# A change to a kernel

A Trainium2 kernel in Tile. Each change is traced through the code before it is run; then its result is given, and at the end why.

## The inputs

From the reference program:

~~~python
D_MODEL = 1024
BATCH = 1
SEQ = 1024
DEPTH = 1
HEAD_DIM = 64
MIX_WIDTH = D_MODEL
N_FOX_HEADS = MIX_WIDTH // (2 * HEAD_DIM)
N_SWA_HEADS = MIX_WIDTH // (2 * HEAD_DIM)
N_SWA_KV_HEADS = 2
SWA_GROUP = N_SWA_HEADS // N_SWA_KV_HEADS
WINDOW = 128
Q_BLOCK = 128
ROPE_THETA = 10000.0
N_MEM = 256
N_XATTN_HEADS = 4
XATTN_HEAD_DIM = D_MODEL // N_XATTN_HEADS
N_GROUPS = 4
EXPERTS_PER_GROUP = 8
N_EXPERTS = N_GROUPS * EXPERTS_PER_GROUP
TOP_K_IN_GROUP = 2
D_EXPERT = 512
ROW_BLOCK = 128
LN_EPS = 1e-5
FOX_W = N_FOX_HEADS * HEAD_DIM
SWA_Q_W = N_SWA_HEADS * HEAD_DIM
SWA_KV_W = N_SWA_KV_HEADS * HEAD_DIM
IN_SIZES = (FOX_W, FOX_W, FOX_W, N_FOX_HEADS, SWA_Q_W, SWA_KV_W, SWA_KV_W)
IN_PROJ_W = sum(IN_SIZES)
kernel_name = 'hybrid_fox_swa_sink_hmoe_deepnorm'
~~~

The reference program's inputs, by name, type and shape:

~~~text
x: float32 [1, 1024, 1024]
mem: float32 [1, 256, 1024]
positions: int32 [1, 1024]
w_in: float32 [1, 1024, 2312]
b_forget: float32 [1, 8]
sinks: float32 [1, 8]
w_mix_out: float32 [1, 1024, 1024]
ln_mix_g: float32 [1, 1024]
ln_mix_b: float32 [1, 1024]
w_xq: float32 [1, 1024, 1024]
w_xkv: float32 [1, 1024, 2048]
w_xout: float32 [1, 1024, 1024]
ln_x_g: float32 [1, 1024]
ln_x_b: float32 [1, 1024]
w_route_group: float32 [1, 1024, 4]
b_route_group: float32 [1, 4]
w_route_expert: float32 [1, 4, 1024, 8]
b_route_expert: float32 [1, 4, 8]
w_exp_gate: float32 [1, 32, 1024, 512]
w_exp_up: float32 [1, 32, 1024, 512]
w_exp_down: float32 [1, 32, 512, 1024]
ln_ffn_g: float32 [1, 1024]
ln_ffn_b: float32 [1, 1024]
~~~

## The kernel

This version passes the check below. Parts that the changes do not touch are left out, as marked.

~~~python
import math
from contextlib import ExitStack
import numpy as np
import concourse.bass as bass
import concourse.tile as tile
from concourse import mybir
from concourse._compat import with_exitstack
F32 = mybir.dt.float32
F32R = mybir.dt.float32r
BF16 = mybir.dt.bfloat16
I32 = mybir.dt.int32
U32 = mybir.dt.uint32
AF = mybir.ActivationFunctionType
OP = mybir.AluOpType
AX = mybir.AxisListType
P = 128
T = 1024
NT = T // P
D = 1024
ND = D // P
NEXP = 32
DE = 512
NEG = -1.0e30
ALPHA = 2.0 ** 0.25
EPS = 1e-5
GSC = 2.0 / ALPHA
SLOTS_A = 19
SLOTS = 27
CAPE = 1024
# ... lines 30 to 41 left out
def layer(ctx, tc, xT, x, memT, pos, wqk, wv, wf, wsq, wskv, b_forget, sinks, w_out, g1, b1,
          wxkv, wxqT, wxo, g2, b2, gb2, wr, br, wgu, wd, g3, b3, invf, out, dbg=None):
    nc = tc.nc
    consts = ctx.enter_context(tc.tile_pool(name="consts", bufs=1))
    sm = ctx.enter_context(tc.tile_pool(name="small", bufs=2))
    dr = ctx.enter_context(tc.tile_pool(name="dr", bufs=1, space=bass.MemoryType.DRAM))
    pools = ExitStack()
    ps = pools.enter_context(tc.tile_pool(name="ps", bufs=1, space=bass.MemoryType.PSUM))
    psS = pools.enter_context(tc.tile_pool(name="psS", bufs=1, space=bass.MemoryType.PSUM))
    blk = ExitStack()
    s4p = ctx.enter_context(tc.tile_pool(name="s4", bufs=SLOTS))
    r0p = ctx.enter_context(tc.tile_pool(name="r0p", bufs=NR))
# ... lines 54 to 59 left out
    def s4(name, shape=(P, 1024), dt=F32):
        if name in LOWS:
            nlow[name] = nlow.get(name, 0) + 1
            if nlow[name] <= NR:
                return r0p.tile(list(shape), dt, tag="r0", name=name)
        if name in LONG:
            return s4a.tile(list(shape), dt, tag="s4a", name=name)
        return s4p.tile(list(shape), dt, tag="s4", name=name)
    def pw1(name, shape=(P, 512), dt=F32):
        return ps.tile(list(shape), dt, tag="w", name=name, bufs=4)
    def pS(name, shape=(P, 1024)):
        return psS.tile(list(shape), F32, tag="S", name=name, bufs=2)
# ... lines 72 to 80 left out
    class Stream:
        def __init__(self, name, srcs, shape, ahead=2):
            self.name, self.srcs, self.shape, self.ahead = name, srcs, list(shape), ahead
            self.raw, self.hl = {}, {}
            self.nl = self.ns = 0
        def load(self, n):
            while self.nl < min(n, len(self.srcs)):
                r = s4(self.name + "r", self.shape)
# ... lines 89 to 91 left out
        def split(self, n):
            self.load(n)
            while self.ns < min(n, len(self.srcs)):
                hi, lo = s4(self.name + "h", self.shape, F32R), s4(self.name + "l", self.shape, F32R)
# ... lines 96 to 98 left out
        def get(self, i, pre=1):
            self.split(i + 1)
            self.load(i + 1 + self.ahead)
# ... lines 102 to 111 left out
    def drain(g):
        for _ in g:
            pass
    def bcast(name, src, pool=None, n=D, q=None):
        v_ = s4(name, (P, n)) if pool is None else pool.tile([P, n], F32, name=name)
        (q or nc.gpsimd).dma_start(v_, bass.AP(tensor=src.tensor, offset=src.offset, ap=[[0, P], [1, n]]))
        return v_
    oT_d = dr.tile([NT, P, ND, P], F32, name="oT_d")
    h1_d = dr.tile([T, D], F32, name="h1_d")
    h2_d = dr.tile([T, D], F32, name="h2_d")
    c_d = dr.tile([8, T], F32, name="c_d")
    y_d = dr.tile([2 * T, D], F32, name="y_d")
    xr, kvr = [], []
    wf_sb = consts.tile([P, ND, 32], F32, name="wf_sb")
    nc.vector.memset(wf_sb, 0.0)
    for k in range(ND):
# ... lines 128 to 132 left out
        if k == 0:
            for a in range(2):
                nc.sync.dma_start(r[:, 512 * a:512 * a + 512], xT[0][:, 512 * a:512 * a + 512])
                ks = slice(a, 1 + 3 * a)
# ... lines 137 to 142 left out
    bf_sb = bcast("bf_sb", b_forget, consts, 8)
    jp = s4("jp", (P, P), I32)
    nc.gpsimd.iota(jp, pattern=[[1, P]], base=0, channel_multiplier=-1)
    identF = consts.tile([P, P], F32, name="identF")
    nc.vector.tensor_scalar(identF, jp, 0.0, None, op0=OP.is_equal)
    identR = consts.tile([P, P], F32R, name="identR")
    nc.vector.tensor_copy(identR, identF)
    identB = consts.tile([P, P], BF16, name="identB")
    nc.vector.tensor_copy(identB, identF)
    low = consts.tile([P, P], BF16, name="low")
    nc.vector.tensor_scalar(low, jp, 0.0, None, op0=OP.is_gt)
    onesB = consts.tile([P, P], BF16, name="onesB")
    nc.vector.memset(onesB, 1.0)
    upto = consts.tile([P, P], F32, name="upto")
    nc.vector.tensor_scalar(upto, jp, 0.0, None, op0=OP.is_ge)
    onesF = consts.tile([P, P], F32, name="onesF")
    nc.vector.memset(onesF, 1.0)
    causal = consts.tile([P, P], BF16, name="causal")
    nc.vector.tensor_scalar(causal, jp, 0.0, -NEG, op0=OP.is_gt, op1=OP.mult)
    sel = consts.tile([P, 8], F32, name="sel")
# ... lines 163 to 174 left out
    ME = [Stream("mem", [memT[a] for a in range(2)], (P, 4, 256))
          for _ in range(2)]
# ... lines 177 to 179 left out
    pi = consts.tile([P, NT], I32, name="pi")
    nc.gpsimd.dma_start(pi, pos)
    iv = consts.tile([P, 32], F32, name="iv")
    nc.gpsimd.dma_start(iv, bass.AP(tensor=invf.tensor, offset=invf.offset, ap=[[0, P], [1, 32]]))
    sinkB = consts.tile([P, 8], F32, name="sinkB")
    nc.gpsimd.dma_start(sinkB, bass.AP(tensor=sinks.tensor, offset=sinks.offset, ap=[[0, P], [1, 8]]))
    nsink = consts.tile([P, 8], F32, name="nsink")
    pf_ = consts.tile([P, NT], F32, name="pf_")
    def rotary():
# ... lines 189 to 198 left out
        nc.vector.tensor_scalar(kk, ang, 1.0 / (2 * math.pi), magic, op0=OP.mult, op1=OP.add)
        nc.vector.tensor_scalar(kk, kk, magic, None, op0=OP.subtract)
        nc.vector.scalar_tensor_tensor(rr, kk, -c1, ang, op0=OP.mult, op1=OP.add)
        nc.vector.scalar_tensor_tensor(rr, kk, -c2_, rr, op0=OP.mult, op1=OP.add)
        nc.vector.scalar_tensor_tensor(rr, kk, -c3, rr, op0=OP.mult, op1=OP.add)
# ... lines 204 to 209 left out
        nc.vector.tensor_scalar(cosT, kk, -2.0, 1.0, op0=OP.mult, op1=OP.add)
# ... lines 211 to 219 left out
    KV = [pS("pkv", (P, 4, 256)) for _ in range(2)]
    pf = [pw1("pf") for _ in range(2)]
    xh, xl, wk_h, wk_l = [], [], [], []
    for k in range(ND):
# ... lines 224 to 230 left out
        if k == 0:
            for a in range(2):
                c, ks = slice(512 * a, 512 * a + 512), slice(a, 1 + 3 * a)
# ... lines 234 to 239 left out
        for t in range(NT):
            ts = slice(t * P, t * P + P)
# ... lines 242 to 250 left out
        if k >= 4:
            SQ.load(k - 3)
# ... lines 253 to 256 left out
    WV.load(2)
    KH = [s4("KH", dt=F32R) for _ in range(2)]
    KL = [s4("KL", dt=F32R) for _ in range(2)]
    Vs = s4("Vs", (P, NT, P))
    def rope_(o, z, n, t):
# ... lines 262 to 264 left out
        cb = cosT[:, t, None, :].to_broadcast([P, 2 * n, 32])
        sb = sinT[:, t, None, :].to_broadcast([P, n, 32])
        nc.vector.tensor_mul(o.rearrange("p (h d) -> p h d", d=32), z.rearrange("p (h d) -> p h d", d=32), cb)
# ... lines 268 to 271 left out
    def k_rope(b):
        src = KV[b]
        tl = slice(4 * b, 4 * b + 4)
# ... lines 275 to 277 left out
        cb, sb = [m[:, tl, None, :].to_broadcast([P, 4, 2, 32]) for m in (cosT, sinT)]
        for a in range(2):
            za = src[:, :, 0:128].rearrange("p t (h a d) -> p t h a d", a=2, d=32)[:, :, :, a]
            nc.vector.tensor_mul(kt[:, :, :, a], za, cb)
# ... lines 282 to 284 left out
        nk = [s4("nk", (P, 4, 2, 2, 64), F32R) for _ in range(2)]
# ... lines 286 to 291 left out
    def k_flip(b, nk):
        ts = slice(4 * b * P, (4 * b + 4) * P)
# ... lines 294 to 305 left out
    def q_proj(t):
        pz = pw1("pz")
        ts = slice(t * P, t * P + P)
# ... lines 309 to 332 left out
    def v_proj(half, t):
# ... lines 334 to 336 left out
        ts = slice(t * P, t * P + P)
# ... lines 338 to 342 left out
    def swa_main():
        st = {}
        def score(t, g):
            if g == 0:
                q_flip(t)
            keys = slice(max(t - 1, 0) * P, max(t - 1, 0) * P + 256)
# ... lines 349 to 355 left out
        def soft1(t, g):
            S = st[t, g]
            m_ = sm.tile([P, 4], F32, name="m_")
            for j in range(4):
                nc.vector.tensor_tensor_reduce(S[:, j], S[:, j], maskW if t else mask0, scale=1.0, scalar=-3.0e38,
                                               op0=OP.add, op1=OP.max, accum_out=m_[:, j:j + 1])
            nc.vector.scalar_tensor_tensor(m_, m_, -1.0, nsink[:, 4 * g:4 * g + 4], op0=OP.mult, op1=OP.min)
            es = sm.tile([P, 4], F32, name="es")
            nc.vector.tensor_sub(es, m_, nsink[:, 4 * g:4 * g + 4])
            nc.scalar.activation(es, es, AF.Exp)
            l_ = sm.tile([P, 4], F32, name="l_")
# ... lines 367 to 389 left out
        def value(t):
# ... lines 391 to 396 left out
            o_ = sm.tile([P, 4, P], F32, name="osw", tag="o2k")
            nc.scalar.activation(o_.rearrange("p a b -> p (a b)"), av, AF.Copy)
            nc.gpsimd.dma_start(oT_d[t][:, 4:8, :], o_)
# ... lines 400 to 423 left out
    def fill1():
# ... lines 425 to 429 left out
        QK.load(2)
# ... lines 431 to 437 left out
    def forget(g):
# ... lines 439 to 444 left out
        z, e_, u, ln, d_, lf, pre = [fg[:, a] for a in range(7)]
# ... lines 446 to 448 left out
        nc.vector.tensor_scalar(u, e_, 1.0, None, op0=OP.add)
        nc.scalar.activation(ln, u, AF.Ln)
        nc.vector.tensor_scalar(d_, u, -1.0, None, op0=OP.add)
# ... lines 452 to 454 left out
        nc.vector.tensor_sub(ln, ln, d_)
        nc.vector.scalar_tensor_tensor(lf, z, 0.0, ln, op0=OP.min, op1=OP.subtract)
# ... lines 457 to 459 left out
        fox_c.extend((lf, pre))
    fox_c = []
    def run_sums():
# ... lines 463 to 466 left out
        cs1 = sm.tile([P, 8 * NT], F32, name="cs1")
# ... lines 468 to 470 left out
        cs2 = sm.tile([8 * NT, P], F32, name="cs2")
        nc.vector.tensor_copy(cs2, pt)
        nc.gpsimd.dma_start(c_d.rearrange("h (t p) -> (h t) p", p=P), cs2)
    def fox_proj(p, res):
        QS = []
        hi, lo = QK.get(2 * p)
        for n in range(2):
            pq = pw1("pq")
            c = slice(n * 512, n * 512 + 512)
# ... lines 480 to 483 left out
            for h in range(2):
                r0, o0 = 64 * h, 64 * (1 - h)
                nc.scalar.activation(qs[r0:r0 + 64, h], pq[r0:r0 + 64], AF.Copy, scale=-0.125)
                nc.vector.scalar_tensor_tensor(qs[o0:o0 + 64, h], pq[r0:r0 + 64], -0.125,
                                               f(qs[r0:r0 + 64, h]), op0=OP.mult, op1=OP.subtract)
            QS.append(qs)
        KS = [s4("KS", (P, T), F32R) for _ in range(2)]
        K2 = s4("K2", (P, T), F32R)
        hi, lo = QK.get(2 * p + 1)
        for n in range(2):
            pq = pw1("pk2")
            c = slice(n * 512, n * 512 + 512)
# ... lines 496 to 498 left out
            for h in range(2):
                r0, o0 = 64 * h, 64 * (1 - h)
                nc.scalar.activation(KS[h][r0:r0 + 64, c], pq[r0:r0 + 64], AF.Copy)
                nc.scalar.activation(KS[h][o0:o0 + 64, c], pq[r0:r0 + 64], AF.Copy)
                nc.vector.tensor_sub(K2[r0:r0 + 64, c], pq[r0:r0 + 64], f(KS[h][r0:r0 + 64, c]))
        CB = [bcast("cB", c_d[2 * p + h, :]) for h in range(2)]
        res.append((QS, KS, K2, CB))
    def fox_main(p, QS, KS, K2, CB, scale):
        st, PT = {}, {}
        def score(i, h):
            n = (i + 1) * P
            qc = slice((i % 4) * P, (i % 4) * P + P)
            r0 = 64 * h
            S = pS("S")
            q = QS[i // 4]
            for c0 in range(0, n, 512):
                w = max(min(512, n - c0), 256)
                cs = slice(c0, c0 + w)
                last = c0 + 512 >= n
                mm(S[:, cs], q[:, h, qc], KS[h][:, cs], start=True, stop=False, skip_group_check=True)
                mm(S[:, cs], q[r0:r0 + 64, h, qc], K2[r0:r0 + 64, cs], start=False, stop=not last,
                   skip_group_check=True)
                if last:
                    mm(S[:, i * P:n], identB, causal, start=False, stop=True, skip_group_check=True)
            m_ = sm.tile([P, 1], F32, name="fm")
            nc.vector.tensor_tensor_reduce(S[:, 0:n], S[:, 0:n], CB[h][:, 0:n], scale=1.0, scalar=3.0e38,
                                           op0=OP.add, op1=OP.min, accum_out=m_)
            p_ = s4("Pf")
            l_ = sm.tile([P, 1], F32, name="fl")
# ... lines 528 to 534 left out
        def flip(i, h):
            p_, _ = st.pop((i, h))
# ... lines 537 to 550 left out
        def value(i2):
# ... lines 552 to 562 left out
            o_ = sm.tile([P, 2, P], F32, name="ofx", tag="o2k")
            nc.scalar.activation(o_.rearrange("p a b -> p (a b)"), av, AF.Copy)
            nc.gpsimd.dma_start(oT_d[2 * i2:2 * i2 + 2, :, p, :].rearrange("t p c -> p t c"), o_)
# ... lines 566 to 600 left out
    for p in range(4):
        if p < 3:
            fl = fox_proj(p + 1, res)
        else:
            ME[0].load(2)
            WK.load(2)
# ... lines 607 to 610 left out
    nhalf = consts.tile([P, 1], F32, name="nhalf")
    nc.vector.memset(nhalf, -0.5)
    def norm1(y, res_, o):
        nc.vector.scalar_tensor_tensor(o, res_, ALPHA, y, op0=OP.mult, op1=OP.add)
        st6 = sm.tile([P, 2, 6], F32, name="st6")
        for a in range(2):
            nc.vector.bn_stats(st6[:, a], o[:, a * 512:a * 512 + 512])
        mv = sm.tile([P, 2], F32, name="mv")
        nc.vector.bn_aggr(mv, st6)
        rs = sm.tile([P, 1], F32, name="rs")
        nc.gpsimd.tensor_scalar(rs, mv[:, 1:2], EPS, None, op0=OP.add)
        nc.gpsimd.tensor_tensor(rs, rs, nhalf, op=OP.pow)
        return mv, rs
    def norm2(t_, mv, rs, g, b, o):
        nc.vector.scalar_tensor_tensor(t_, t_, mv[:, 0:1], g, op0=OP.subtract, op1=OP.mult)
        nc.vector.scalar_tensor_tensor(o, t_, rs, b, op0=OP.mult, op1=OP.add)
# ... lines 627 to 660 left out
    def out_main():
# ... lines 662 to 665 left out
        for t in range(NT):
            oh, ol = o_hl.pop(t)
            py = pS("py")
            for k in range(ND):
                wh, wl = wo[k]
                for n in range(2):
                    c = slice(n * 512, n * 512 + 512)
# ... lines 673 to 682 left out
            mv, rs = norm1(py, raw_x.pop(t), h1)
            norm2(h1, mv, rs, g1v, b1v, h1)
# ... lines 685 to 687 left out
    XQ.load(2)
    drain(out_main())
    Ah, Al = {}, {}
    def a_main():
        for h in range(4):
# ... lines 693 to 695 left out
            for f2 in range(4):
                pa = pw1("pa", (P, 2, 256))
                for ff in range(2):
                    fs_ = slice((2 * f2 + ff) * P, (2 * f2 + ff + 1) * P)
# ... lines 700 to 705 left out
                hs = slice(256 * (h % 2), 256 * (h % 2) + 256)
# ... lines 707 to 709 left out
    for _ in range(7):
# ... lines 711 to 726 left out
    for t in range(NT):
        for r in (2 * t, 2 * t + 1):
            nc.gpsimd.dma_start(y_d[r * P:r * P + P, :], zero)
# ... lines 730 to 733 left out
        for k in range(ND):
            for n in range(2):
                c = slice(n * 512, n * 512 + 512)
                mm3(S2[:, c], a_[:, k], b_[:, k], Ah[k // 2, n][:, k % 2], Al[k // 2, n][:, k % 2], k == 0, k == ND - 1)
        m_ = sm.tile([P, 4], F32, name="xm")
        nc.vector.tensor_reduce(m_, S, axis=AX.X, op=OP.max)
        nc.vector.tensor_scalar(m_, m_, -0.0625, None, op0=OP.mult)
        p_ = s4("Px", (P, 4, 256))
        l_ = sm.tile([P, 4], F32, name="xl_")
# ... lines 743 to 749 left out
        if t == NT - 3:
            ME[1].load(2)
        if t == NT - 2:
            WVm.load(2)
# ... lines 754 to 756 left out
    def b_main():
        m_ = [ME[1].get(0), ME[1].get(1)]
        for h in range(4):
            vh, vl = s4("vh", (P, 2, 256), F32R), s4("vl", (P, 2, 256), F32R)
            for c in range(2):
                hi, lo = WVm.get(2 * h + c)
                if c == 0:
                    XO.load(2 * h + 2)
# ... lines 765 to 773 left out
            for mb in range(2):
                ms = slice(mb * P, mb * P + P)
                for n in range(2):
                    cs = slice(n * 512, n * 512 + 512)
# ... lines 778 to 791 left out
    gb_sb = consts.tile([P, 2, ND], F32, name="gb_sb")
    nc.gpsimd.dma_start(gb_sb, gb2)
    br40 = consts.tile([P, 40], F32, name="br40")
    nc.vector.memset(br40[:, 4:8], 2.0 * NEG)
    for a, c, n in ((0, 0, 4), (4, 8, 32)):
        nc.gpsimd.dma_start(br40[:, c:c + n], bass.AP(tensor=br.tensor, offset=br.offset + a, ap=[[0, P], [1, n]]))
    wg = consts.tile([P, ND, 80], F32, name="wg")
# ... lines 799 to 806 left out
    csn = consts.tile([P, 40], F32, name="csn")
    nc.vector.tensor_scalar(csn, pgb[:, 0:40], -1.0, None, op0=OP.mult)
    nc.vector.tensor_add(br40, br40, pgb[:, 40:80])
    i36 = consts.tile([P, 36], I32, name="i36")
    nc.gpsimd.iota(i36, pattern=[[1, 36]], base=0, channel_multiplier=0)
    base = consts.tile([P, 36], F32, name="base")
    nc.vector.tensor_scalar(base[:, 0:4], i36[:, 0:4], 1024.0, None, op0=OP.mult)
    nc.vector.tensor_scalar(base[:, 4:36], i36[:, 4:36], -4.0, 1024.0, op0=OP.add, op1=OP.mult)
    tok = consts.tile([P, NT], I32, name="tok")
    nc.gpsimd.iota(tok, pattern=[[P, NT]], base=0, channel_multiplier=1)
    M36 = consts.tile([P, NT, 36], BF16, name="M36")
    Mc = consts.tile([P, NT + 1, 36], BF16, name="Mc")
    nc.vector.memset(Mc[:, 0], 0.0)
    prow = consts.tile([P, NT, 8], I32, name="prow")
    nc.vector.memset(prow, 0)
    far = s4("far", (P, 512), I32)
    nc.vector.memset(far, FAR)
    asg = consts.tile([P, NT, 2, 2], I32, name="asg")
    for c in range(2):
        nc.gpsimd.iota(asg[:, :, c, 0], pattern=[[2 * P, NT]], base=c, channel_multiplier=2)
# ... lines 827 to 835 stand in the diff
    io1 = consts.tile([P, P], BF16, name="io1")
    nc.vector.tensor_copy(io1, io_i)
    tokc = consts.tile([P, NT, 2], BF16, name="tokc")
    nc.gpsimd.iota(io_i[:, 0:NT], pattern=[[0, NT]], base=0, channel_multiplier=1)
    nc.vector.tensor_copy(tokc[:, :, 0], io_i[:, 0:NT])
    nc.gpsimd.iota(io_i[:, 0:NT], pattern=[[1, NT]], base=0, channel_multiplier=0)
    nc.vector.tensor_copy(tokc[:, :, 1], io_i[:, 0:NT])
    acc2 = consts.tile([P, 2, 2], F32, name="acc2")
    nc.vector.memset(acc2, 0.0)
    xg2 = []
    def first_rows():
        ig = consts.tile([P, 2], I32, name="ig")
        nc.vector.scalar_tensor_tensor(ig, acc2[:, :, 1], float(P), acc2[:, :, 0], op0=OP.mult, op1=OP.add)
        for c in range(2):
            x_ = s4("xg")
            i_ = nc.gpsimd.indirect_dma_start(
                out=x_, out_offset=None, in_=h2_d,
# ... lines 853 to 858 stand in the diff
    def route_a(t, pl):
        lg = lgt[:, t % 2]
        mv, rs = stats.pop(t)
        nc.vector.scalar_tensor_tensor(lg, csn, mv[:, 0:1], pl, op0=OP.mult, op1=OP.add)
        nc.vector.scalar_tensor_tensor(lg, lg, rs, br40, op0=OP.mult, op1=OP.add)
        m8 = sm.tile([P, 2, 8], F32, name="m8")
        i8 = sm.tile([P, 2, 8], U32, name="i8")
        q_ = sm.tile([P, 8], F32, name="rq")
        nc.vector.max(m8[:, 0], lg[:, 0:8])
        nc.vector.max_index(i8[:, 0], m8[:, 0], lg[:, 0:8])
        goh = sm.tile([P, 4], F32, name="goh")
        nc.vector.tensor_tensor(goh, io32[:, 0:4], i8[:, 0, 0:1].to_broadcast([P, 4]), op=OP.not_equal)
        el = sm.tile([P, 32], F32, name="el")
        nc.vector.scalar_tensor_tensor(el.rearrange("p (g e) -> p g e", e=8),
                                       goh[:, :, None].to_broadcast([P, 4, 8]), NEG,
                                       lg[:, 8:40].rearrange("p (g e) -> p g e", e=8),
# ... lines 875 to 885 stand in the diff
        _, _, m8, q_ = rts[t][:4]
        nmg, sg, dx, ex = q_[:, 0:1], q_[:, 1:2], q_[:, 2:3], q_[:, 4:8]
        lg = lgt[:, t % 2]
        nc.vector.tensor_add(Mc[:, t + 1], Mc[:, t], M36[:, t])
        nc.vector.tensor_scalar(nmg, m8[:, 0, 0:1], -1.0, None, op0=OP.mult)
        nc.scalar.activation(ex, lg[:, 0:4], AF.Exp, bias=nmg, accum_out=sg)
        nc.vector.tensor_sub(dx, m8[:, 1, 1:2], m8[:, 1, 0:1])
        nc.scalar.activation(dx, dx, AF.Exp)
        nc.vector.scalar_tensor_tensor(sg, dx, 1.0, sg, op0=OP.add, op1=OP.mult)
        nc.vector.tensor_scalar(sg, sg, 1.0 / GSC, None, op0=OP.mult)
# ... lines 896 to 898 left out
    def route_b(t, first=False):
        pr = pav("pr", (P, 36))
        mm(pr, low, M36[:, t], start=True, stop=False)
        mm(pr, onesB, Mc[:, t], start=False, stop=True)
        vs = sm.tile([P, 2], F32, name="vs")
        nc.vector.scalar_tensor_tensor(vs, pr[:, 4:6], 1.0, M36[:, t, 4:6], op0=OP.add, op1=OP.mult)
        oh = sm.tile([P, 2, P], BF16, name="oh")
        nc.vector.tensor_tensor(oh, io1[:, None, :].to_broadcast([P, 2, P]),
                                vs[:, :, None].to_broadcast([P, 2, P]), op=OP.is_equal)
        rk = sm.tile([P, 36], F32, name="rk")
        rts[t] += (rk, oh)
        if first:
# ... lines 911 to 913 left out
        nc.vector.tensor_add(rk, pr, base)
# ... lines 915 to 920 left out
    def route_c(t):
        if t < NT - 1:
            rows2(t)
        goh, oh12, _, _, rk, _ = rts.pop(t)
        nc.vector.tensor_mul(oh12, oh12, rk[:, None, 4:36].to_broadcast([P, 2, 32]))
        with nc.allow_low_precision(reason="a whole number below 2^24 and zeros"):
            nc.vector.tensor_reduce(prow[:, t, 1:3], oh12, axis=AX.X, op=OP.add)
        new = []
        for c in (1, 2):
            new.append(nc.gpsimd.indirect_dma_start(
# ... lines 931 to 944 stand in the diff
            out=grec_d, out_offset=bass.IndirectOffsetOnAxis(ap=gp[:, 0:1], axis=0),
            in_=prow[:, t, :], in_offset=None))
        for i_ in new:
            for j_ in scat:
                tc.declare_no_dep(i_.ins, j_.ins, reason="distinct slots")
            scat.append(i_)
    order = list(range(4))
    for g in range(3):
# ... lines 953 to 959 stand in the diff
            for k in ks:
                w_ = alloc("wgu" if k < ND else "wd")
                i_ = (q or nc.sync).dma_start(w_, wgu[e, k * P:k * P + P].rearrange("p a c -> p (a c)") if k < ND
                                       else wd[e, (k - ND) * P:(k - ND + 1) * P])
                if (e, k) == (order[PRE[-1] // 12], PRE[-1] % 12):
                    tc.add_manual_dep(i_.ins, xg2[1][1], mybir.DependencyInfo(
                        mybir.DependencyClass.Sync, mybir.DependencyReason.DATA), reason="order")
                WG[e, k] = w_
    todo = [(s, k) for s in range(NEXP) for k in range(12)]
    def r0_(name):
        return r0p.tile([P, 1024], F32, tag="r0", name=name)
    def ld_ws(n):
        while NEXP * 12 - len(todo) < n and todo:
            s, k = todo.pop(0)
            i = 12 * s + k - RX
            if 0 <= i < 3 * (NR + SLOTS) and i % (NR + SLOTS) < NR:
                ld_w(order[s], [k], alloc=r0_)
            else:
                ld_w(order[s], [k])
# ... lines 979 to 998 left out
    HALF = [slice(0, 512), slice(512, 1024)]
    nst = {}
    def norm_pre(t, py, a):
        c = HALF[a]
        if a == 0:
            nst[t] = s4("h2"), sm.tile([P, 2, 6], F32, name="st6")
        h2, st6 = nst[t]
        nc.vector.scalar_tensor_tensor(h2[:, c], hrs[t][:, c], ALPHA, py[a], op0=OP.mult, op1=OP.add)
        nc.vector.bn_stats(st6[:, a], h2[:, c])
    def norm_stats(t):
        hrs.pop(t)
        mv = sm.tile([P, 2], F32, name="mv")
        nc.vector.bn_aggr(mv, nst[t][1])
        rs = sm.tile([P, 1], F32, name="rs")
        nc.gpsimd.tensor_scalar(rs, mv[:, 1:2], EPS, None, op0=OP.add)
        nc.gpsimd.tensor_tensor(rs, rs, nhalf, op=OP.pow)
        stats[t] = mv, rs
    def norm_post(t):
        h2 = nst.pop(t)[0]
        mv, rs = stats[t]
        for c in HALF:
            nc.vector.scalar_tensor_tensor(h2[:, c], h2[:, c], mv[:, 0:1], g2v[:, c], op0=OP.subtract, op1=OP.mult)
        for c in HALF:
            nc.vector.scalar_tensor_tensor(h2[:, c], h2[:, c], rs, b2v[:, c], op0=OP.mult, op1=OP.add)
        (nc.gpsimd if t < NT - 1 else nc.scalar).dma_start(h2_d[t * P:t * P + P, :], h2)
    tail = ctx.enter_context(ExitStack())
    tail.enter_context(tc.manual_schedule(engines={mybir.EngineType.PE}))
    ld_h1(0)
    for t in range(NT):
        th, tl = pTx.pop(t)
        py = [pS("py2")[:, 0:512] for _ in range(2)]
        ld_h1(t + 1)
        for n in range(2):
            c = HALF[n]
            for k in range(8):
                mm3(py[n], th[:, k], tl[:, k], Bh[k // 2, n][:, k % 2], Bl[k // 2, n][:, k % 2], k == 0, k == 7)
                if (n, k) == (0, 1) and t > 0:
                    u_flip(t - 1, 1)
                    norm_post(t - 1)
                if (n, k) == (0, 3) and t > 0:
                    route_a(t - 1, logits(t - 1))
# ... lines 1040 to 1046 stand in the diff
                if (n, k) == (1, 4) and t > 0:
                    route_c(t - 1)
                if (n, k) == (1, 5) and t + 1 < NT:
                    x_flip(t + 1)
        norm_pre(t, py, 1)
        norm_stats(t)
        ld_ws(PRE[t])
    tail.close()
    tail.enter_context(tc.manual_schedule(engines={mybir.EngineType.PE, mybir.EngineType.DVE}))
    u_flip(NT - 1, 1)
    norm_post(NT - 1)
# ... lines 1058 to 1064 left out
    route_b(NT - 1, first=True)
# ... lines 1066 to 1068 left out
    cnt = consts.tile([P, 36], I32, name="cnt")
    nc.vector.tensor_copy(cnt, pc)
    cls = consts.tile([1, NEXP + 1], I32, name="cls")
    nc.vector.tensor_scalar(cls[:, 0:NEXP], cnt[0:1, 4:36], 1, 0, op0=OP.subtract, op1=OP.max)
    nc.vector.tensor_scalar(cls[:, 0:NEXP], cls[:, 0:NEXP], 2 * P - 1, None, op0=OP.min)
    nc.vector.tensor_scalar(cls[:, 0:NEXP], cls[:, 0:NEXP], 5, None, op0=OP.arith_shift_right)
    ov = sm.tile([1, 2], F32, name="ov")
    nc.vector.tensor_reduce(ov[:, 0:1], pc[0:1, 4:36], axis=AX.X, op=OP.max)
    nc.vector.tensor_reduce(ov[:, 1:2], pc[0:1, 0:3], axis=AX.X, op=OP.max)
    nc.vector.scalar_tensor_tensor(cls[:, NEXP:NEXP + 1], ov[:, 0:1], 2.0, ov[:, 1:2], op0=OP.mult, op1=OP.max)
# ... lines 1079 to 1081 left out
    m4p = ctx.enter_context(tc.tile_pool(name="m4", bufs=1, reuse_waits="tile"))
    psm = ctx.enter_context(tc.tile_pool(name="psm", bufs=1, space=bass.MemoryType.PSUM, reuse_waits="tile"))
    def pm(name, shape, bufs):
        return psm.tile(list(shape), F32, tag=name, name=name, bufs=bufs)
    def m4(name, tag, bufs, shape=(P, 1024), dt=F32):
        return m4p.tile(list(shape), dt, tag=tag, name=name, bufs=bufs)
    kinds = {k_: n for n, k_ in enumerate(
        [("t", r0) for r0 in (0, 64, 96, 128, 160, 192)] + [("y", 0), ("y", P)])}
    gkinds = {k_: n for n, k_ in enumerate((a, r0) for a in "AB" for r0 in (0, 64, P, P + 64))}
    ri = m4("ri", "xo", 1, (NEXP, 2, 2 * P, 2), I32)
    nc.gpsimd.dma_start(ri[:, 0].rearrange("p c o -> p (c o)"),
                        rec_d.rearrange("(e c) o -> e (c o)", e=NEXP)[:, 0:4 * P])
    rd = ri[:, 1].rearrange("p (o c) d -> p o (c d)", o=2)
    rt_ = m4("rt_", "xoT", 1, (NEXP, 2, 8, NEXP), I32)
# ... lines 1096 to 1098 left out
    idx = consts.tile([P, len(kinds), NEXP], I32, name="idx")
    gts = consts.tile([P, 8, NEXP], I32, name="gts")
    ra, rg = rt_[:, 0], rt_[:, 1]
    for q in range(4):
        rows = slice(32 * q, 32 * q + 32)
        for k0, k1, b0 in ((0, 1, 0), (1, 6, 2)) if q == 0 else ((0, 1, 1), (5, 6, 7)) if q == 1 else ():
            nc.vector.tensor_scalar(idx[rows, k0:k1], ra[:, b0:b0 + k1 - k0], 1, None, op0=OP.arith_shift_right)
        nc.vector.tensor_copy(idx[rows, 6:8], ra[:, q:8:4])
        nc.vector.tensor_copy(gts[rows, 0:4], rg[:, q % 2:8:2])
        nc.vector.tensor_copy(gts[rows, 4:8], rg[:, 0:8:2])
    def ix(key, e):
        return idx[:, kinds[key], e:e + 1]
    def gx(key, e):
        return gts[:, gkinds[key], e:e + 1].bitcast(F32)
    ET = mybir.EngineType
    def free(i_, keys):
        for k_ in keys:
            tc.declare_no_dep(i_.ins, group=k_, reason="distinct rows")
    def gather(dst, src, ix_, lim):
        return nc.gpsimd.indirect_dma_start(
            out=dst, out_offset=None, in_=src, in_offset=bass.IndirectOffsetOnAxis(ap=ix_, axis=0),
            bounds_check=lim, oob_is_err=False)
    def xp(xg, xt_, r0, n, part):
        rows = slice(r0, r0 + n)
        pt = pm("w", (P, 4, n), 4)
        for j in range(4):
            c = 4 * part + j
            nc.tensor.transpose(pt[:, j], xg[rows, c * P:c * P + P], identF[rows, rows])
        dst = xt_[:, 4 * part:4 * part + 4, rows]
# ... lines 1128 to 1131 left out
    class Unit:
        def __init__(self, R, e, gate, xrow, r0, y):
            self.R, self.e, self.gate, self.xrow, self.r0, self.y = R, e, gate, xrow, r0, y
        def up(self, xt_, r0, k):
            R, e = self.R, self.e
            n = P // R
# ... lines 1138 to 1141 left out
            for h in range(n):
                mm(self.pg[R * h:R * h + R], xt_[:, k, r0:r0 + R], w_[:, :, h * w:h * w + w],
                   start=k == 0, stop=k == ND - 1, skip_group_check=True)
            if k == ND - 1:
                a_ = m4("a_", "a_", 2, (P, w))
# ... lines 1147 to 1149 left out
        def flip(self):
            nb = 2 if self.R == 64 else 1
# ... lines 1152 to 1154 left out
            self.aT = m4("aT", "aT", 2, (P, nb, P))
            nc.scalar.activation(self.aT, pt, AF.Copy)
        def down(self):
            R, e = self.R, self.e
            n = P // R
            w = D // n
            self.py = py = pm("pyd", (P, w), 2)
            for c in range(4):
                lt = self.aT[:, c % 2, 64 * (c // 2):64 * (c // 2) + 64] if R == 64 else \
                    self.aT[:, 0, 32 * c:32 * c + 32]
                for h in range(n):
                    mm(py[R * h:R * h + R], lt, WG[e, ND + c][:, h * w:h * w + w],
                       start=c == 0, stop=c == 3, skip_group_check=True)
        def store(self):
            R, e = self.R, self.e
            n = P // R
            w = D // n
            to = slice(self.r0, self.r0 + R)
            for h in range(n):
                rows, c = slice(R * h, R * h + R), slice(h * w, h * w + w)
                nc.vector.scalar_tensor_tensor(self.y[to, c], self.py[rows], self.gate[rows], self.xrow[to, c],
                                               op0=OP.mult, op1=OP.add)
    def scatter(e, y, dst):
        i_ = nc.gpsimd.indirect_dma_start(
            out=y_d, out_offset=bass.IndirectOffsetOnAxis(ap=dst, axis=0),
            in_=y, in_offset=None, bounds_check=2 * T - 1, oob_is_err=False)
        free(i_, [f"y{g}" for g in range(4)] + [f"c{g}" for g in range(4) if g != e // 8])
# ... lines 1182 to 1217 stand in the diff
    CE = [ET.DVE, ET.Pool, ET.Activation]
    def comb_rest(g, j0, n_g):
        for j in range(j0, 9):
            if j < 8:
                when(n_g > j * P if j > j0 else None, comb_load, g, j)
            if j > j0:
                when(n_g > (j - 1) * P if j - 1 > j0 else None, comb_ab, g, j - 1)
    def when(cond, fn, *a):
        if cond is None:
            fn(*a)
        else:
            with tc.If(cond):
                fn(*a)
    def block(e, n_e, j):
        iw = sm.tile([P, 4, 2], I32, name="iw")
        r0 = e * CAPE + j * P
        nc.gpsimd.dma_start(iw[:, 0], rec_d[r0:r0 + P, :])
        for u in range(2):
            for h in range(2):
                nc.gpsimd.dma_start(iw[64 * h:64 * h + 64, 2 + u],
                                    rec_d[r0 + 64 * u:r0 + 64 * u + 64, :])
        nc.vector.tensor_scalar(iw[:, 1, 0:1], iw[:, 0, 0:1], 1, None, op0=OP.arith_shift_right)
        xo = m4("xo", "xo", 1)
        gather(xo, h2_d, iw[:, 1, 0:1], T - 1)
        xo_ = m4("xoT", "xoT", 1, (P, ND, P))
        for part in range(2):
            xp(xo, xo_, 0, P, part)
        y_ = m4("y_", "y_", 2)
        for u in range(2):
            with tc.If(n_e > j * P + 64 * u):
                un = Unit(64, e, iw[:, 2 + u, 1:2].bitcast(F32), xo, 64 * u, y_)
                for k in range(ND):
                    un.up(xo_, 64 * u, k)
                un.flip()
                un.down()
                un.store()
                scatter(e, y_[64 * u:64 * u + 64], iw[0:64, 2 + u, 0:1])
    def overflow():
        for e in range(NEXP):
# ... lines 1257 to 1267 stand in the diff
                    comb_a(g, j)
                    comb_b(g, j, True)
    xgs, xts, ns = {}, {}, {}
    def ld_g(s):
        if s < NEXP:
            e = order[s]
            ns[s] = nc.values_load(cnt[0:1, 4 + e:5 + e], engines=[POOL], min_val=0, max_val=T)
            if s < 2:
                xgs[s] = xg2[s][0]
                return
            xgs[s] = m4("xg", "xg", 3)
            gather(xgs[s][0:64], h2_d, idx[0:64, kinds["t", 0], e:e + 1], T - 1)
            with tc.If(ns[s] > 64):
                gather(xgs[s][64:96], h2_d, ix(("t", 64), e)[0:32], T - 1)
                with tc.If(ns[s] > 96):
                    gather(xgs[s][96:128], h2_d, ix(("t", 96), e)[0:32], T - 1)
    def nxt(s, part):
        if s < NEXP:
            xp(xgs[s], xts[s], 0, 64, part)
    def units(s, c):
        e = order[s]
        n = c // 2 + 1
        Rs = [64] * (n - 1) + [64 if c % 2 else 32]
        ks = [("A" if R == 64 else "B", 64 * i) for i, R in enumerate(Rs)]
        ys = [m4("y_", "y_", 2) for _ in range(0, n, 2)]
        us = [Unit(R, e, gx(k_, e), xgs[s] if i < 2 else xos[s], 64 * (i % 2), ys[i // 2])
              for i, (R, k_) in enumerate(zip(Rs, ks))]
# ... lines 1295 to 1306 stand in the diff
                down(us[0])
                us[1].flip()
                for part in range(2):
                    xp(xos[s], xo_, 0, sum(Rs[2:]), part)
            for j in range(ND + 4 * len(ws) - 4):
                for i, u in enumerate(ws):
                    k = j - 4 * i
                    if 0 <= k < ND:
                        u.up(*src[b + i], k)
                        if u is us[-1] and n > 1 and k in (3, 5):
                            nxt(s + 1, k // 4)
                if j < 2 and n > 1 and b == 0:
                    xp(xgs[s], xts[s], 64, Rs[1], j)
                if j == 2 and b and n == 4:
                    down(us[1])
                if j == 9:
                    ws[0].flip()
        if n > 1:
            down(us[-2])
        else:
            nxt(s + 1, 0)
            nxt(s + 1, 1)
# ... lines 1329 to 1340 stand in the diff
                with tc.If(ns[s] > P + 64):
                    gather(xos[s][64:128], h2_d, ix(("t", P + 64), e)[0:64], T - 1)
        cl = nc.values_load(cls[0:1, e:e + 1], engines=EW, min_val=0, max_val=7)
        for c in tc.Switch({q: cl for q in EW}, 8):
            units(s, c)
    first, last, ng = {}, {}, {}
    def at(d, s, *job):
        d.setdefault(s, []).append(job)
    for g in range(3):
        s0 = order.index(8 * g + 7) + 1
# ... lines 1351 to 1356 stand in the diff
                ng[g] = nc.values_load(cnt[0:1, g:g + 1], engines=CE, min_val=0, max_val=T)
            fn = {"load": comb_load, "ab": comb_ab}[kind]
            when(ng[g] > j * P, fn, g, j)
    ctx.enter_context(tc.manual_schedule())
    ld_g(0)
# ... lines 1362 to 1369 stand in the diff
    ld_ws(36)
    for s in range(NEXP):
        ld_g(s + 2)
# ... lines 1373 to 1387 stand in the diff
_INVF = (10000.0 ** (-np.arange(32, dtype=np.float64) / 32)).astype(np.float32)
def layout(i):
    a = lambda v: np.ascontiguousarray(np.asarray(v))
    w_in = a(i["w_in"])[0]
    x = a(i["x"])[0]
    wqk = np.stack([w_in[:, o + p * 128:o + p * 128 + 128].reshape(8, 128, 128).transpose(1, 0, 2)
                    for p in range(4) for o in (0, 512)])
    wf = w_in[:, 1536:1544].reshape(8, 128, 8).transpose(1, 0, 2)
    kvq = a(i["w_xkv"])[0].reshape(8, 128, 16, 128).transpose(2, 1, 0, 3)
    wo = a(i["w_mix_out"])[0]
    rows = [wo[:512]]
    for j in range(4):
        for g in range(2):
            r = 512 + (g * 4 + j) * 64
            rows.append(wo[r:r + 64])
    wo = np.concatenate(rows).reshape(8, 128, 1024)
    wre = a(i["w_route_expert"])[0]
    wr = np.concatenate([a(i["w_route_group"])[0], wre.transpose(1, 0, 2).reshape(1024, 32)], axis=1)
    br = np.concatenate([a(i["b_route_group"])[0], a(i["b_route_expert"])[0].reshape(32)])
    wgu = np.stack([a(i["w_exp_gate"])[0], a(i["w_exp_up"])[0]], axis=2)
    return {
        "xT": x.T.reshape(8, 128, 1024), "x": x, "memT": a(i["mem"])[0].T.reshape(2, 4, 128, 256).transpose(0, 2, 1, 3),
        "pos": a(i["positions"])[0].reshape(8, 128).T, "wqk": wqk,
# ... lines 1411 to 1414 left out
        "wxqT": a(i["w_xq"])[0].T.reshape(8, 128, 1024), "wxo": a(i["w_xout"])[0].reshape(8, 128, 1024),
# ... lines 1416 to 1421 left out
def kernel(**inputs):
# ... lines 1423 to 1428 left out
    for name, v in layout(inputs).items():
        v = np.ascontiguousarray(v)
        arrays[f"in_{name}_dram"] = v
        args.append(nc.dram_tensor(f"in_{name}_dram", v.shape, _mybir.dt.from_np(v.dtype), kind="ExternalInput").ap())
# ... lines 1433 to 1437 left out
~~~

## The check

Each version is built for the chip and then run in the instruction-level simulator with its race detector on. The run must end, and the outputs must be finite and agree with the reference within bounds. A version can fail by a data race, a semaphore race, a deadlock, NaN or inf, wrong values, a read of memory that it has not written, or a refusal by the build. The simulator fills memory that was never written with NaN and refuses most reads of bytes that still belong to an earlier tile. Tile gives a tile its slot at its first write; tiles of one tag take their slots in the order in which the code first writes them, while other ready work may be reordered; a deadlock over slots is found when the kernel is built.

## Change 1, to the kernel above

~~~diff
--- before.py
+++ after.py
@@ -827,9 +827,9 @@
     nc.vector.tensor_copy(prow[:, :, 5:7], asg[:, :, :, 0])
     nc.vector.tensor_copy(prow[:, :, 0], tok)
     rec_d = dr.tile([NEXP * CAPE, 2], I32, name="rec_d")
-    grec_d = dr.tile([4 * T, 8], I32, name="grec_d")
+    grec_d = dr.tile([8 * T, 8], I32, name="grec_d")
     nc.gpsimd.dma_start(rec_d.rearrange("(p c) o -> p (c o)", p=P), far)
-    nc.gpsimd.dma_start(grec_d.rearrange("(p c) o -> p (c o)", p=P), far[:, 0:256])
+    nc.gpsimd.dma_start(grec_d.rearrange("(p c) o -> p (c o)", p=P), far)
     scat = []
     io_i = consts.tile([P, P], I32, name="io_i")
     nc.gpsimd.iota(io_i, pattern=[[1, P]], base=1, channel_multiplier=0)
@@ -853,6 +853,9 @@
                 in_offset=bass.IndirectOffsetOnAxis(ap=ig[:, c:c + 1], axis=0))
             xg2.append((x_, i_.ins.name))
     lgt = consts.tile([P, 2, 40], F32, name="lgt")
+    oh2 = [consts.tile([P, 2, 36], F32, name=f"oh2{a}") for a in "ab"]
+    for o_ in oh2:
+        nc.vector.memset(o_, 0.0)
     io32 = consts.tile([P, 32], F32, name="io32")
     nc.vector.tensor_copy(io32, i36[:, 0:32])
     rts = {}
@@ -875,11 +878,12 @@
                                        op0=OP.mult, op1=OP.add)
         nc.vector.max(m8[:, 1], el)
         nc.vector.max_index(i8[:, 1], m8[:, 1], el)
-        oh12 = sm.tile([P, 2, 32], F32, name="oh12")
+        oh12 = oh2[t % 2][:, :, 0:32]
         nc.vector.tensor_tensor(oh12, io32[:, None, :].to_broadcast([P, 2, 32]),
                                 i8[:, 1, 0:2, None].to_broadcast([P, 2, 32]), op=OP.is_equal)
         nc.vector.tensor_scalar(goh, goh, -1.0, 1.0, op0=OP.mult, op1=OP.add)
         nc.vector.tensor_add(M36[:, t, 4:36], oh12[:, 0], oh12[:, 1])
+        nc.vector.tensor_sub(goh[:, 3:4], goh[:, 3:4], M36[:, t, 35:36])
         nc.vector.tensor_copy(M36[:, t, 0:4], goh)
         rts[t] = (goh, oh12, m8, q_)
     def gates_(t):
@@ -931,14 +935,15 @@
                 out=rec_d, out_offset=bass.IndirectOffsetOnAxis(ap=prow[:, t, c:c + 1], axis=0),
                 in_=asg[:, t, c - 1], in_offset=None))
         gp = sm.tile([P, 3], I32, name="gp")
-        nc.vector.tensor_mul(goh, goh, rk[:, 0:4])
+        o_ = oh2[t % 2]
+        nc.vector.tensor_mul(o_[:, 0, 32:36], goh, rk[:, 0:4])
         with nc.allow_low_precision(reason="a whole number below 2^24 and zeros"):
-            nc.vector.tensor_reduce(gp[:, 0:1], goh, axis=AX.X, op=OP.add)
+            nc.vector.tensor_reduce(gp[:, 0:1], o_[:, :, 31:36], axis=AX.XY, op=OP.add)
         nc.vector.tensor_scalar(gp[:, 1:2], gp[:, 0:1], P - 1, 3,
                                 op0=OP.bitwise_and, op1=OP.logical_shift_left)
         nc.vector.tensor_scalar(gp[:, 2:3], gp[:, 0:1], 7, 7,
                                 op0=OP.logical_shift_right, op1=OP.bitwise_and)
-        nc.vector.tensor_scalar(gp[:, 0:1], gp[:, 0:1], 3 * T, None, op0=OP.bitwise_and)
+        nc.vector.tensor_scalar(gp[:, 0:1], gp[:, 0:1], 7 * T, None, op0=OP.bitwise_and)
         nc.vector.tensor_tensor(gp[:, 0:1], gp[:, 0:1], gp[:, 1:2], op=OP.bitwise_or)
         nc.vector.tensor_tensor(gp[:, 0:1], gp[:, 0:1], gp[:, 2:3], op=OP.bitwise_or)
         new.append(nc.gpsimd.indirect_dma_start(
@@ -953,7 +958,7 @@
         for k in range(4):
             order += [8 * g + 4 + k, 8 * g + 8 + k]
     order = order[:20] + [20, 21, 24, 22, 23] + list(range(25, 32))
-    assert sorted(order) == list(range(NEXP))
+    assert sorted(order) == list(range(NEXP)) and order[-1] == NEXP - 1
     WG = {}
     def ld_w(e, ks, q=None, alloc=s4):
         if e < NEXP:
@@ -1040,7 +1045,7 @@
                     gates_(t - 1)
                 if (n, k) == (1, 0):
                     norm_pre(t, py, 0)
-                if (n, k) == (1, 1) and t > 0:
+                if (n, k) == (1, 2) and t > 0:
                     route_b(t - 1)
                 if (n, k) == (1, 3):
                     u_flip(t, 0)
@@ -1182,36 +1187,52 @@
         tc.add_to_no_dep_group(f"y{e // 8}", i_.ins)
     PEN, ACT_, DVE_, POOL = ET.PE, ET.Activation, ET.DVE, ET.Pool
     EW = [PEN, ACT_, DVE_, POOL]
-    gra = m4("gra", "gra", 1, (P, 4, 8, 8), I32)
+    gra = m4("gra", "gra", 1, (P, 5, 8, 8), I32)
     cb = {}
+    def gra_load(a, b, to, q):
+        q.dma_start(gra[:, to:to + b - a].rearrange("p g j c -> p g (j c)"),
+                    grec_d.rearrange("(g p j) c -> p g (j c)", p=P, j=8)[:, a:b])
+    fi = consts.tile([P, 2, 2], I32, name="fi")
+    for b in range(2):
+        own = ix(("y", P * b), NEXP - 1)
+        nc.vector.tensor_scalar(fi[:, b, 0:1], own, 1, None, op0=OP.arith_shift_right)
+        nc.vector.tensor_scalar(fi[:, b, 1:2], own, 1, None, op0=OP.bitwise_xor)
+    def y_gather(r_, ix_, g):
+        i_ = gather(r_, y_d, ix_, 2 * T - 1)
+        free(i_, [f"y{a}" for a in range(4) if a != g])
+        tc.add_to_no_dep_group(f"c{g}", i_.ins)
     def comb_load(g, j):
         cb[g, j] = r0, r1 = [r0_(n) for n in ("r0", "r1")]
         gr = gra[:, g, j]
         for r_, c in ((r0, 5), (r1, 6)):
-            i_ = gather(r_, y_d, gr[:, c:c + 1], 2 * T - 1)
-            free(i_, [f"y{a}" for a in range(4) if a != g])
-            tc.add_to_no_dep_group(f"c{g}", i_.ins)
+            y_gather(r_, gr[:, c:c + 1], min(g, 3))
+    def ln(t_):
+        n = t_.shape[0]
+        st6 = sm.tile([P, 2, 6], F32, name="st6")
+        for a in range(2):
+            nc.vector.bn_stats(st6[0:n, a], t_[:, a * 512:a * 512 + 512])
+        mv = sm.tile([P, 2], F32, name="mv")
+        nc.vector.bn_aggr(mv[0:n], st6[0:n])
+        return mv[0:n]
+    def ln_out(t_, mv, o_, ix_, again=False):
+        n = t_.shape[0]
+        rs = sm.tile([P, 1], F32, name="rs")[0:n]
+        nc.gpsimd.tensor_scalar(rs, mv[:, 1:2], EPS * GSC * GSC, None, op0=OP.add)
+        nc.gpsimd.tensor_tensor(rs, rs, nhalf[0:n], op=OP.pow)
+        norm2(t_, mv, rs, g3v[0:n], b3v[0:n], o_)
+        i_ = nc.gpsimd.indirect_dma_start(
+            out=out, out_offset=bass.IndirectOffsetOnAxis(ap=ix_, axis=0),
+            in_=o_, in_offset=None, bounds_check=T - 1, oob_is_err=False)
+        if not again:
+            free(i_, ["out"])
+            tc.add_to_no_dep_group("out", i_.ins)
     def comb_a(g, j):
         r0, r1 = cb[g, j]
         nc.vector.tensor_add(r0, r0, r1)
-        st6 = sm.tile([P, 2, 6], F32, name="st6")
-        for a in range(2):
-            nc.vector.bn_stats(st6[:, a], r0[:, a * 512:a * 512 + 512])
-        mv = sm.tile([P, 2], F32, name="mv")
-        nc.vector.bn_aggr(mv, st6)
-        cb[g, j] = r0, r1, mv
+        cb[g, j] = r0, r1, ln(r0)
     def comb_b(g, j, again=False):
         r0, r1, mv = cb.pop((g, j))
-        rs = sm.tile([P, 1], F32, name="rs")
-        nc.gpsimd.tensor_scalar(rs, mv[:, 1:2], EPS * GSC * GSC, None, op0=OP.add)
-        nc.gpsimd.tensor_tensor(rs, rs, nhalf, op=OP.pow)
-        norm2(r0, mv, rs, g3v, b3v, r1)
-        i_ = nc.gpsimd.indirect_dma_start(
-            out=out, out_offset=bass.IndirectOffsetOnAxis(ap=gra[:, g, j, 0:1], axis=0),
-            in_=r1, in_offset=None, bounds_check=T - 1, oob_is_err=False)
-        if not again:
-            free(i_, ["out"])
-            tc.add_to_no_dep_group("out", i_.ins)
+        ln_out(r0, mv, r1, gra[:, g, j, 0:1], again)
     def comb_ab(g, j):
         comb_a(g, j)
         comb_b(g, j)
@@ -1257,11 +1278,13 @@
             n_e = nc.values_load(cnt[0:1, 4 + e:5 + e], engines=EW, min_val=0, max_val=T)
             with tc.If(n_e > 2 * P):
                 ld_w(e, range(12), nc.gpsimd)
-                for j in range(2, T // P):
+                for j in range(0 if e == NEXP - 1 else 2, T // P):
                     with tc.If(n_e > j * P):
                         block(e, n_e, j)
-        for g in range(4):
-            n_g = nc.values_load(cnt[0:1, g:g + 1], engines=CE, min_val=0, max_val=T)
+        gra_load(7, 8, 4, nc.gpsimd)
+        for g in range(5):
+            c = 35 if g == 4 else g
+            n_g = nc.values_load(cnt[0:1, c:c + 1], engines=CE, min_val=0, max_val=T)
             for j in range(8):
                 with tc.If(n_g > j * P):
                     comb_load(g, j)
@@ -1295,12 +1318,20 @@
         xo_ = m4("xoT", "xoT", 1, (P, ND, P)) if n > 2 else None
         src = [(xts[s], 0), (xts[s], 64), (xo_, 0), (xo_, 64)]
         def down(u):
+            i = us.index(u)
+            b, rows = i // 2, slice(0, 64 * (i % 2) + u.R)
+            if s == NEXP - 1:
+                to = slice(u.r0, u.r0 + u.R)
+                nc.vector.tensor_add(fr[b][to], fr[b][to], u.xrow[to])
+                u.xrow = fr[b]
             u.down()
             u.store()
-            i = us.index(u)
             if i % 2 or i == n - 1:
-                rows = 64 * (i % 2) + u.R
-                scatter(e, ys[i // 2][0:rows], ix(("y", P * (i // 2)), e)[0:rows])
+                if s == NEXP - 1:
+                    y_ = ys[b][rows]
+                    ln_out(y_, ln(y_), fr[b][rows], fi[rows, b, 0:1])
+                else:
+                    scatter(e, ys[b][rows], ix(("y", P * b), e)[rows])
         for b in range(0, n, 2):
             ws = us[b:b + 2]
             if b:
@@ -1329,12 +1360,18 @@
         us[-1].flip()
         down(us[-1])
     xos = {}
+    fr = []
     def step(s):
         e = order[s]
         if s + 1 < NEXP:
             xts[s + 1] = m4("xgT", "xgT", 2, (P, ND, P))
         xos[s] = m4("xo", "xo", 1)
+        if s == NEXP - 1:
+            fr.extend(r0_("fr") for _ in range(2))
+            y_gather(fr[0], fi[:, 0, 1:2], 3)
         with tc.If(ns[s] > P):
+            if s == NEXP - 1:
+                y_gather(fr[1], fi[:, 1, 1:2], 3)
             gather(xos[s][0:32], h2_d, ix(("t", P), e)[0:32], T - 1)
             with tc.If(ns[s] > P + 32):
                 gather(xos[s][32:64], h2_d, ix(("t", P + 32), e)[0:32], T - 1)
@@ -1351,6 +1388,9 @@
         for j, d in enumerate((1, 3, 5, 7) if g < 2 else (1, 2, 3, 4)):
             at(first, s0 + d, "load", g, j)
             at(last, s0 + d + (2 if g < 2 else 1), "ab", g, j)
+    for j in range(2):
+        at(first, NEXP - 1, "load", 3, j)
+        at(last, NEXP - 1 + j, "ab", 3, j)
     def jobs(d, s):
         for kind, g, j in d.get(s, ()):
             if g not in ng:
@@ -1362,8 +1402,7 @@
     ld_g(1)
     ld_ws(WX)
     g3v, b3v = bcast("g3v", g3, m4p, q=nc.sync), bcast("b3v", b3, m4p, q=nc.sync)
-    nc.sync.dma_start(gra.rearrange("p g j c -> p g (j c)"),
-                      grec_d.rearrange("(g p j) c -> p g (j c)", p=P, j=8))
+    gra_load(0, 4, 0, nc.sync)
     xts[0] = m4("xgT", "xgT", 2, (P, ND, P))
     nxt(0, 0)
     nxt(0, 1)
@@ -1373,15 +1412,11 @@
         jobs(first, s)
         step(s)
         ld_ws(12 * (s + 4))
-        if s == NEXP - 1:
-            g = 3
-            n_g = nc.values_load(cnt[0:1, g:g + 1], engines=CE, min_val=0, max_val=T)
-            for j in range(2):
-                when(n_g > j * P, comb_load, g, j)
         jobs(last, s)
-    for j in range(2):
-        when(n_g > j * P, comb_ab, g, j)
-    when(n_g > 2 * P, comb_rest, g, 2, n_g)
+    for s in range(NEXP, NEXP + 4):
+        jobs(first, s)
+        jobs(last, s)
+    when(ng[3] > 2 * P, comb_rest, 3, 2, ng[3])
     ov = nc.values_load(cls[0:1, NEXP:NEXP + 1], engines=EW, min_val=0, max_val=2 * T)
     with tc.If(ov > 4 * P):
         overflow()
~~~

### Trace

1. The diff, hunk by hunk.
- `grec_d` grows to `[8*T, 8]`, filled from all of `far`.
- New `oh2`, two `[P, 2, 36]` fp32 consts, zeroed.
- `oh12` becomes `oh2[t % 2][:, :, 0:32]`; `goh[:, 3:4]` loses `M36[:, t, 35:36]`.
- `route_c`: product into `o_[:, 0, 32:36]`, XY reduce over columns 31:36, mask `7 * T`.
- Assert `order[-1] == 31`.
- `route_b(t - 1)` moves from (1, 1) to (1, 2).
- `gra` gets 5 groups; new `gra_load`, `fi`, `y_gather`, `ln`, `ln_out`.
- `overflow`: expert 31 from j = 0, `gra_load(7, 8, 4)`, five groups.
- `down`: at s = 31, adds into `fr`, then `ln_out` replaces `scatter`.
- `step`: two `fr` tiles on tag `r0`, gathered from `y_d`.
- Group 3 jobs enter `first` and `last`.
- `gra_load(0, 4, 0)` replaces the whole load.
- The tail runs `jobs` for s = 32..35, then `comb_rest`.

2. Fill and assert. 8192 × 8 words over 128 partitions is 512 words each, the width of `far`. The printed slice ends with `list(range(25, 32))`, so `order[-1]` is 31.

3. Is the new `gp` a valid, unique row? `i36[:, 35]` = 35, so `base` column 35 is (35 − 4) × 1024 = 31744.
- Group 3 token without expert 31: `goh[3]` = 1, column 31 of `oh12` is 0, sum 3072 + rank.
- Group 3 token with expert 31: `goh[3]` = 1 − 1 = 0; column 31 holds 31744 + r in one row; `o_[:, 1, 32:36]` keeps its memset zero.
- 31744 & 7168 = 7168, since 31 & 7 = 7. With r = 130: (130 & 127) << 3 = 16, (31874 >> 7) & 7 = 249 & 7 = 1, row 7185, that is g = 7, p = 2, j = 1. Largest row 8191.
- `oh12 * rk` precedes this reduce in `route_c`; `oh2[t % 2]` is rewritten only by `route_a(t + 2)`.
All sums stay under 2^24.

4. Moved `route_b`. It still follows `route_a` and `gates_` at (0, 3) and precedes `route_c` at (1, 4). `M36[:, t, 0:4]` now excludes expert 31's tokens, so group 3's count and ranks shrink consistently with step 3. The lines forming `pc` are left out.

5. `gra_load`. The view `(g p j) c -> p g (j c)` has g = 8192 / 1024 = 8. `gra_load(0, 4, 0)` writes `gra[:, 0:4]`, 64 words per group on both sides. Who writes `gra[:, 4]` before it is read? Only g = 4 in `overflow` reads it, after `gra_load(7, 8, 4, nc.gpsimd)`. The growth is 256 bytes per partition.

6. `fi`. `("y", 0)` and `("y", P)` are kinds 6 and 7, written on all four quadrants by `tensor_copy(idx[rows, 6:8], ...)`. `asg[..., c, 0]` = 2 × token + c, so `>> 1` is the token and `^ 1` the partner row. Source and destination are both I32. For an empty record, FAR ^ 1 and FAR >> 1 meet `bounds_check` 2T − 1 and T − 1; the value of FAR is left out. The existing `("t", ...)` indices are the same FAR >> 1 against T − 1.

7. Is the arithmetic the same? `store` gives y = py × gate + xrow. Before, the two `y_d` rows were summed: y_a + y_b. Now `fr` = y_partner + xrow, then py × gate + `fr` = y_partner + y_own. In case c = 3 (`Rs` = [64, 64]): `down(us[0])` updates `fr[0][0:64]`, `down(us[1])` updates `fr[0][64:128]`, and `ln_out` on rows 0:128 overwrites `fr[0]` after both stores. In case c = 4 (`Rs` = [64, 64, 32]): i = 2, b = 1, rows 0:32 of `fr[1]`; c ≥ 4 means count > 128, the same condition as the `tc.If(ns[s] > P)` that gathers `fr[1]`. `u.xrow` is reset per case because `us` is rebuilt. The `tensor_add` inputs share the slice `to`, so both start in one quadrant.

8. Is the partner row of `y_d` complete at the gather? The partner expert lies in 24..30, all at earlier steps. `y_gather(..., 3)` frees only y0, y1, y2 and keeps the dependency on `y3`; `scatter` for e // 8 = 3 does not free `c3`. With s = 31 no longer scattering, the group 3 loads hoisted ahead of `step(31)` read rows written by experts 24..30 only, which is exactly the reduced group 3. Read-after-write is kept by the unfreed `y3` key.

9. Rows of `fr` that the gather skips. With count 70, partitions 70..127 are out of bounds and the gather skips them; c = 69 >> 5 = 2, `Rs` = [64, 32], and `tensor_add` reads rows 64:96. Is rows 70..95 a refused read? Their results are per-partition and the scatter drops them through `fi[rows, b, 0:1]` out of bounds. The simulator refuses most reads of bytes of an earlier tile; whether a skipped index counts as a write under the new name, the Trainium skill does not say. The gather's destination pattern is the full tile, as in `comb_load`, and `comb_a`'s `tensor_add(r0, r0, r1)` spans all 128 rows for a partial block. No failure can be derived from the printed lines; this point stays open.

10. Slots on tag `r0`. At s = 31, `jobs(first)` writes four tiles (loads j = 0, 1), then `fr[0]`, `fr[1]`. Group 2: `order.index(23)` = 24, s0 = 25, loads at 26..29, `ab` at 27..30, all released before s = 31. Weights: `ld_ws(12 * 32)` at s = 28 finishes `todo`; some weights may sit in `r0`. Before, four tiles were first written after `step(31)`; now up to six coexist with expert 31's weights. Can a load wait on a slot held by a weight whose matmul follows in `step(31)`? That depends on NR and RX, which are left out, so the count cannot be formed. `fr[1]` is first written inside an `If` and read in `Switch` cases, the shape that `xos[s]` has too.

11. Job order. `first[31]` runs `values_load` into `ng[3]` before any `ab`; `last[31]` has j = 0, `last[32]` has j = 1, reached by the new loop. `cb[3, j]` is set before it is popped.

12. Writes to `out`. Expert 31's tokens and the reduced group 3 are disjoint, so the `out` no-dependency group holds. `ln` and `ln_out` slice `st6[0:n]`, `mv[0:n]`, `rs[0:n]`, `nhalf[0:n]` alike. In `overflow`, blocks from j = 0 write expert 31's rows of `y_d` only under its own `tc.If(n_e > 2 * P)`, g = 4 uses `cnt` column 35 and key `min(4, 3)`, and `again` is True, so those rewrites stay ordered.

13. Weighing. No fault certain on every schedule follows from the printed lines. Possible ones, in order met: a slot cycle or refusal at build on tag `r0` (step 10, constants unseen), then a refused read of skipped `fr` rows (step 9). The riskiest new access is `y_gather(fr[0], fi[:, 0, 1:2], 3)`, closed by `free(i_, [f"y{a}" for a in range(4) if a != g])`, which keeps the wait on group 3's scatters. The forecast is a pass.

Verdict before the run: it passes the check (chance of passing: 66 in 100).

### Result

The version passed the check.

## Why change 1 passed

A near version deadlocked:

~~~text
DeadlockException: Deadlock detected!
Tile oh2_6646 (needed by I-6648, InstMemset from kernel.py::858) is waiting for a slot of tag 'oh2' (without tag= or offset=, a tile's tag is its name) of pool 'consts' (bufs=1); all of that tag's slots are held by oh2_6645.
Tile wgu_7912 (needed by I-7913, InstDMACopy from kernel.py::967) is waiting for a slot of tag 'r0' of pool 'r0p' (bufs=7); all of that tag's slots are held by B0_6192, B0_6193, B0_6312, B0_6313, B0_6432, B0_6433, B0_6540.
If the tiles on a line above must be live at the same time, raise bufs= for their tag or give some of them another tag.
  line 1469, in kernel: with _tile.TileContext(nc) as tc:
~~~

From that version to this one:

~~~diff
--- before.py
+++ after.py
@@ -854,5 +854,5 @@
             xg2.append((x_, i_.ins.name))
     lgt = consts.tile([P, 2, 40], F32, name="lgt")
-    oh2 = [consts.tile([P, 2, 36], F32, name="oh2") for _ in range(2)]
+    oh2 = [consts.tile([P, 2, 36], F32, name=f"oh2{a}") for a in "ab"]
     for o_ in oh2:
         nc.vector.memset(o_, 0.0)
@@ -1046,5 +1046,5 @@
                 if (n, k) == (1, 0):
                     norm_pre(t, py, 0)
-                if (n, k) == (1, 1) and t > 0:
+                if (n, k) == (1, 2) and t > 0:
                     route_b(t - 1)
                 if (n, k) == (1, 3):
~~~

The message supplies the rule: without `tag=` or `offset=`, a tile's tag is its name. `consts` has `bufs=1`, so one name gets one slot. The near version named both tiles `"oh2"`. The memset loop writes `oh2_6645` first, which takes the slot. That tile is released only after its last access in `route_c` (even t), while the memset I-6648 of `oh2_6646` waits for the slot. The message names the waiter and the holder; the code closes the cycle. `route_c(2)` multiplies `oh2[0]` by `rk`, which comes from `pr` and so from `Mc[:, 2]`, and `Mc[:, 2]` adds `M36[:, 1]`, which `route_a(1)` computes from `oh2[1]`. So `oh2[0]` cannot be released before `oh2[1]` is written.

`name=f"oh2{a}"` for `a in "ab"` gives the tags `oh2a` and `oh2b`, one slot each. Both tiles stay live through the routing loop, where `oh2[t % 2]` alternates, and row 1, columns 32:36 keep their memset zero for the XY reduce. Each tile costs 2 × 36 × 4 = 288 bytes per partition.

The second line, `wgu_7912` waiting on tag `r0` (bufs=7, held by seven `B0` tiles), is likely a consequence of the routing loop being stuck. The `r0` lines are the same in the passing version, where that loop finishes. No run of the name fix alone is shown; the other differing line moves `route_b` and touches no tag. Tile found the deadlock while building, so no program reached a chip.

The trace in hindsight. The verdict rested on step 8, with step 7's arithmetic: the unfreed `y3` key orders the `fr` gather. The trace never tested the tags of the two new `oh2` tiles in a `bufs=1` pool; step 1 only lists them, and that is where the near version broke. Steps 4, 6 and 10 rested on left-out lines (`pc`, FAR, NR, RX), and step 9 stayed open. The pass settles step 10's slot cycle for this build (the message shows `r0p` has bufs=7, against up to six tiles at s = 31, the four loads and the two new `fr` tiles) and step 9's skipped `fr` rows for the simulator on these inputs. Whether `overflow` ran is not shown.

To carry over. When a change creates several tiles in a loop or comprehension from a `bufs=1` pool, check that those live at the same time have distinct names or tags, or that `bufs=` is raised for their tag, since an untagged tile's tag is its name.
